# A change to a kernel

A Trainium2 kernel in Tile. Each change is traced through the code before it is run; then its result is given, and at the end why.

## The inputs

From the reference program:

~~~python
D_MODEL = 1024
BATCH = 1
SEQ = 512
DEPTH = 1
HG_HEADS = 4
HG_HD = 128
HG_WIDTH = HG_HEADS * HG_HD
HG_CHUNK = 64
NSA_HEADS = 8
NSA_KV_HEADS = 2
NSA_HD = 64
NSA_GROUP = NSA_HEADS // NSA_KV_HEADS
NSA_WIDTH = NSA_HEADS * NSA_HD
NSA_KV_WIDTH = NSA_KV_HEADS * NSA_HD
N_BRANCH = 3
CMP_BLOCK = 32
CMP_STRIDE = 16
CMP_HIDDEN = 256
SLC_BLOCK = 64
SLC_TOPK = 16
SLC_Q_CHUNK = 64
WIN = 512
WIN_Q_BLOCK = 128
MIX_WIDTH = HG_WIDTH + NSA_WIDTH
ROPE_DIM = NSA_HD // 4
ROPE_THETA = 500000.0
D_FF = 2816
CONV_W = 3
EPS = 1e-6
NEG = -1e30
IN_SIZES = [HG_WIDTH] * 4 + [NSA_WIDTH] + [NSA_KV_WIDTH] * 6 + [N_BRANCH * NSA_HEADS]
IN_COLS = sum(IN_SIZES)
kernel_name = "hymba_hgrn2_nsa_convffn_adaln"
_drawn_inputs = setup_inputs
def setup_inputs(seed: int = 0) -> dict:
    key = jax.random.key(seed)
    ks = jax.random.split(key, 24)
    f32 = jnp.float32
    def nrm(k, shape, s):
        return jax.random.normal(k, shape, f32) * s
    return {
        "x": nrm(ks[0], (BATCH, SEQ, D_MODEL), 1.0),
        "c": nrm(ks[1], (BATCH, D_MODEL), 1.0),
        "positions": (jnp.arange(SEQ, dtype=jnp.int32)[None]
                      + jax.random.randint(ks[2], (BATCH, 1), 0, 4096, dtype=jnp.int32)),
        "w_ada": nrm(ks[3], (DEPTH, D_MODEL, 6 * D_MODEL), D_MODEL ** -0.5),
        "b_ada": nrm(ks[4], (DEPTH, 6 * D_MODEL), 0.02),
        "norm1_g": 1.0 + nrm(ks[5], (DEPTH, D_MODEL), 0.02),
        "w_in": nrm(ks[6], (DEPTH, D_MODEL, IN_COLS), D_MODEL ** -0.5),
        "lb_logits": nrm(ks[7], (DEPTH + 1, HG_WIDTH), 1.0),
        "hg_norm_g": 1.0 + nrm(ks[8], (DEPTH, HG_HD), 0.02),
        "q_norm_g": 1.0 + nrm(ks[9], (DEPTH, NSA_HD), 0.02),
        "k_norm_g": 1.0 + nrm(ks[10], (DEPTH, N_BRANCH, NSA_HD), 0.02),
        "pe_cmp": nrm(ks[11], (DEPTH, 2, CMP_BLOCK, NSA_HD), 0.02),
        "w_cmp1": nrm(ks[12], (DEPTH, 2, CMP_BLOCK * NSA_HD, CMP_HIDDEN), (CMP_BLOCK * NSA_HD) ** -0.5),
        "w_cmp2": nrm(ks[13], (DEPTH, 2, CMP_HIDDEN, NSA_HD), CMP_HIDDEN ** -0.5),
        "w_out": nrm(ks[14], (DEPTH, MIX_WIDTH, D_MODEL), MIX_WIDTH ** -0.5),
        "norm2_g": 1.0 + nrm(ks[15], (DEPTH, D_MODEL), 0.02),
        "w_up": nrm(ks[16], (DEPTH, D_MODEL, 2 * D_FF), D_MODEL ** -0.5),
        "conv_w": nrm(ks[17], (DEPTH, CONV_W, 2 * D_FF), CONV_W ** -0.5),
        "conv_b": nrm(ks[18], (DEPTH, 2 * D_FF), 0.02),
        "w_down": nrm(ks[19], (DEPTH, D_FF, D_MODEL), D_FF ** -0.5),
    }
def setup_inputs(seed=0):
    import zlib
    import numpy as np
    out = dict(_drawn_inputs(seed))
    spreads = {}
    factors = {'norm1_g': 6.484,
     'hg_norm_g': 8.0,
     'q_norm_g': 8.0,
     'k_norm_g': 8.0,
     'pe_cmp': 64.0,
     'norm2_g': 17.031,
     'conv_b': 19.956}
    for name, (base, spread) in spreads.items():
        noise = np.random.default_rng([zlib.crc32(name.encode()), seed]).standard_normal(out[name].shape)
        drawn = base * np.exp(spread * noise) if base else spread * noise
        out[name] = __import__('jax').numpy.asarray(drawn.astype(out[name].dtype))
    for name, factor in factors.items():
        out[name] = (out[name] * factor).astype(out[name].dtype)
    return out
~~~

## The kernel

This version passes the check below. Parts that the changes do not touch are left out, as marked.

~~~python
from contextlib import ExitStack
import numpy as np
import concourse.bass as bass
import concourse.tile as tile
from concourse import mybir
from concourse._compat import with_exitstack
F32 = mybir.dt.float32
F32R = mybir.dt.float32r
BF16 = mybir.dt.bfloat16
I32 = mybir.dt.int32
AF = mybir.ActivationFunctionType
ALU = mybir.AluOpType
AX = mybir.AxisListType
PSUM = bass.MemoryType.PSUM
P = 128
T = 512
NT = T // P
D = 1024
KT = D // P
FF = 2816
NFF = FF // P
EPS = 1e-6
NEG = -1e30
HD = 64
NCMP = 31
LEVELS = (1, 2, 4, 8, 16, 32, 64)
C_IDENT = 0
C_LMASK = 128
C_CMASK = C_LMASK + 64 * len(LEVELS)
C_CAUS = C_CMASK + NT * 32
C_BLK = C_CAUS + P
C_INV = C_BLK + 4
C_ANY = C_INV + 8
C_COLS = C_ANY + NT
ROPE_INV = [1.0, 0.1939227432012558, 0.03760603070259094, 0.007292664609849453,
# ... lines 36 to 54 left out
    return c
@with_exitstack
def hybrid_layer_kernel(ctx: ExitStack, tc: tile.TileContext, d: dict, out: bass.AP, dbg=None):
    nc = tc.nc
    ve, sc, gp, pe, sp = nc.vector, nc.scalar, nc.gpsimd, nc.tensor, nc.sync
    cst = ctx.enter_context(tc.tile_pool(name="cst", bufs=1))
    gran = ctx.enter_context(tc.tile_pool(name="gran", bufs=32))
    wp = ctx.enter_context(tc.tile_pool(name="wp", bufs=2))
    tp = ctx.enter_context(tc.tile_pool(name="tp", bufs=2))
    sm = ctx.enter_context(tc.tile_pool(name="sm", bufs=4))
    psum = ctx.enter_context(tc.tile_pool(name="psum", bufs=8, space=PSUM))
    ctx.enter_context(tc.manual_schedule())
    uid = [0]
    def nm(s):
        uid[0] += 1
        return f"{s}_{uid[0]}"
    def G(shape, dt=F32, s="g"):
        return gran.tile([P] + list(shape), dt, tag="g", name=nm(s))
    def PS(s="ps"):
        return psum.tile([P, 512], F32, tag="b", name=nm(s))
    def TMP(shape, dt=F32, tag="tmp"):
        n = 1
        for a in shape[1:]:
            n *= a
        if n > 256:
            return tp.tile(shape, dt, tag="t2", name=nm(tag), bufs=8)
        return tp.tile(shape, dt, tag="t1", name=nm(tag), bufs=4)
    def SM(shape, tag, dt=F32):
        return sm.tile(shape, dt, tag=tag, name=nm(tag))
    def f32(ap):
        return ap.bitcast(F32)
    def split(hi, lo, src, eng=None):
        sc.copy(hi, src)
        (eng or ve).tensor_tensor(lo, src, f32(hi), ALU.subtract)
    def mm3(o, ah, al, bh, bl, start, stop):
        pe.matmul(o, ah, bh, start=start, stop=False, skip_group_check=True)
        pe.matmul(o, ah, bl, start=False, stop=False, skip_group_check=True)
        pe.matmul(o, al, bh, start=False, stop=stop, skip_group_check=True)
    def dump(name, ap):
        if dbg is not None:
            o = nc.dram_tensor("dbg_" + name, ap.shape, F32, kind="ExternalOutput").ap()
            sp.dma_start(o, f32(ap))
            dbg.append(name)
    def emit(*streams):
        st = [[0, max(n, 1), g] for g, n in streams]
        while st:
            e = min(st, key=lambda e: e[0] / e[1])
            e[0] += 1
            try:
                next(e[2])
            except StopIteration:
                st.remove(e)
    def chain(*gens):
        for g in gens:
            yield from g
    x_view = d["x"].rearrange("b (i p) c -> p (b i) c", p=P)
    ada_view = d["w_ada"].rearrange("b (k p) c -> p (b k) c", p=P)
    win_view = d["w_in"].rearrange("b (k p) c -> p (b k) c", p=P)
    wo_view = d["w_out"].rearrange("b (k p) c -> p (b k) c", p=P)
    wu_view = d["w_up"].rearrange("b (k p) c -> p (b k) c", p=P)
    wd_view = d["w_down"].rearrange("b (k p) c -> p (b k) c", p=P)
    w1_view = d["w_cmp1"].rearrange("b v (m p) c -> p (b v) m c", p=P)
    out_view = out.rearrange("b (i p) c -> p (b i) c", p=P)
    def load(name, shape, *pieces):
        return name, shape, pieces
    def cols256(name, view, col, k0=0, nk=KT):
        return load(name, [nk, 256], (slice(None), view[:, k0:k0 + nk, col:col + 256]))
    loads = [load("q0", [4, 512], (slice(None), win_view[:, 0:4, 2048:2560])),
             load("q4", [4, 512], (slice(None), win_view[:, 4:8, 2048:2560])),
             cols256("ks", win_view, 2816), cols256("kw", win_view, 3072)]
    loads.append(cols256("hq0", win_view, 0))
    for k0 in (0, 4):
        loads.append(load(f"a{k0}", [4, 280], ((slice(None), slice(None), slice(0, 256)),
                                               win_view[:, k0:k0 + 4, 2560:2816]),
                          ((slice(None), slice(None), slice(256, 280)), win_view[:, k0:k0 + 4, 3328:3352])))
    loads += [cols256("hf1", win_view, 768), cols256("hq1", win_view, 256)]
    loads += [load(f"w1{m}", [2, 4, 256], *[((slice(None), b), w1_view[:, b, 4 * m:4 * m + 4, :])
                                            for b in range(2)]) for m in range(4)]
    loads += [cols256(f"hv{p}", win_view, 1024 + 256 * p) for p in range(2)]
    loads += [cols256(f"hg{p}", win_view, 1536 + 256 * p) for p in range(2)]
    loads += [cols256(f"on{q}", wo_view, 256 * q, 4, 4) for q in range(4)]
    loads += [load(f"oh{r}", [2, D], (slice(None), wo_view[:, 2 * r:2 * r + 2])) for r in range(2)]
    for f in range(NFF):
        loads.append(load(f"up{f}", [2, KT, P], *[((slice(None), s), wu_view[:, :, s * FF + f * P:s * FF + (f + 1) * P])
                                                  for s in range(2)]))
    for half in range(2):
        for k0 in range(0, NFF, 4):
            nk = min(4, NFF - k0)
            loads.append(load(f"dn{half}_{k0}", [nk, 512],
                              (slice(None), wd_view[:, k0:k0 + nk, half * 512:half * 512 + 512])))
    issued = []
    def issue():
        if len(issued) < len(loads):
            name, shape, pieces = loads[len(issued)]
            raw = wp.tile([P] + shape, F32, tag="raw", name=nm("raw"))
            for sl, src in pieces:
                sp.dma_start(raw[sl], src)
            issued.append(raw)
    taken = [0]
    def take(name):
        i = taken[0]
        assert loads[i][0] == name, (loads[i][0], name)
        while len(issued) < min(i + 2, len(loads)):
            issue()
        taken[0] += 1
        return issued[i]
    def parts(raw, eng=None):
        hi = wp.tile(list(raw.shape), F32R, tag="whi", name=nm("whi"))
        lo = wp.tile(list(raw.shape), F32R, tag="wlo", name=nm("wlo"))
        split(hi, lo, raw, eng)
        return hi, lo
    ahead = []
    def piece():
        name, _, _ = loads[taken[0] - 1] if ahead_raw else loads[taken[0]]
        if not ahead_raw:
            raw = take(name)
            if name.startswith(("hq", "hf")):
                ahead_raw.extend(raw[:, :, j * P:(j + 1) * P] for j in range(2))
            elif name.startswith("up"):
                ahead_raw.extend(raw[:, s] for s in range(2))
            elif raw.shape[1] == 4 and raw.shape[2] == 256:
                ahead_raw.append(raw)
            else:
                n = raw.shape[1] // 2 if raw.shape[2] == 256 else 2
                ahead_raw.extend(raw[:, a:a + n] for a in range(0, raw.shape[1], n))
        second = name.startswith("up") and len(ahead_raw) == 1
        ahead.append(parts(ahead_raw.pop(0), gp if second else None))
    ahead_raw = []
    def next_parts(more=True):
        if not ahead:
            piece()
        w = ahead.pop(0)
        if more:
            piece()
        return w
    crow = cst.tile([8, P], F32, name="crow")
    sp.dma_start(crow, d["c"].rearrange("b (k p) -> (b k) p", p=P))
    cb = cst.tile([P, C_COLS], F32, name="cb")
    sc.dma_start(cb, d["consts"])
    ident = cb[:, C_IDENT:C_IDENT + P]
    vrow = cst.tile([72, P], F32, name="vrow")
    sc.dma_start(vrow[0:48], d["b_ada"].rearrange("b (k p) -> (b k) p", p=P))
    sc.dma_start(vrow[48:56], d["norm1_g"].rearrange("b (k p) -> (b k) p", p=P))
    sc.dma_start(vrow[56:64], d["norm2_g"].rearrange("b (k p) -> (b k) p", p=P))
    sc.dma_start(vrow[64:72], d["lb_logits"].rearrange("b (k p) -> (b k) p", p=P))
    ada = []
    def load_ada():
        k = len(ada)
        r = []
        for s in range(2):
            t = G([KT, P], s="ada")
            sp.dma_start(t, ada_view[:, :, s * D + k * P:s * D + (k + 1) * P])
            r.append(t)
        ada.append(r)
    load_ada()
    xs = []
    for i in range(NT):
        xi = G([D], s="x")
        sp.dma_start(xi, x_view[:, i, :])
        xs.append(xi)
    raw_f = []
    def load_f():
        r = len(raw_f)
        t = G([4, 256], s="rawf")
        sp.dma_start(t, win_view[:, 4 * r:4 * r + 4, 512:768])
        raw_f.append(t)
    issue()
    load_f()
# ... lines 223 to 226 left out
    posi = cst.tile([P, NT], I32, name="posi")
    sp.dma_start(posi, d["positions"].rearrange("b (i p) -> p (b i)", p=P))
    gains = cst.tile([P, 4, HD], F32, name="gains")
    sp.dma_start(gains[:, 0], d["q_norm_g"][0].partition_broadcast(P))
    sp.dma_start(gains[:, 1:4], d["k_norm_g"][0].partition_broadcast(P))
    ones = cst.tile([P, P], F32, name="ones")
    ve.memset(ones, 1.0)
    mhalf = cst.tile([P, 16], F32, name="mhalf")
# ... lines 235 to 237 left out
    csig = cst.tile([P, 8], F32, name="csig")
    sc.activation(csig, vps[:, 0:8], AF.Tanh, scale=0.5)
    cs = cst.tile([P, 8], F32, name="cs")
# ... lines 241 to 243 left out
    vt = cst.tile([P, 72], F32, name="vt")
    ve.tensor_copy(vt, vps[:, 8:80])
    bsc1 = cst.tile([P, 8], F32, name="bsc1")
    ve.tensor_scalar(bsc1, vt[:, 8:16], 1.0, None, ALU.add)
    ss1 = cst.tile([P, NT], F32, name="ss1")
    rs1 = cst.tile([P, NT], F32, name="rs1")
    def rstd(o, s, scale, eps):
        n = s.shape[-1]
        ve.tensor_scalar(o, s, scale, eps, ALU.mult, ALU.add)
        gp.tensor_tensor(o, o, mhalf[:, 0:n], ALU.pow)
    xnT = [G([2, T], s="xnT") for _ in range(4)]
    def xn_flip(i):
        for half in range(2):
            ps = PS()
            for k in range(4):
                kk = half * 4 + k
                pe.transpose(ps[:, k * P:(k + 1) * P], xs[i][:, kk * P:(kk + 1) * P], ident)
            for e in range(2):
                src = ps[:, e * 256:e * 256 + 256].rearrange("p (k t) -> p k t", k=2)
                ve.tensor_copy(xnT[2 * half + e][:, :, i * P:(i + 1) * P], src)
    a1 = cst.tile([P, 8], F32, name="a1")
    sh1 = cst.tile([P, 8], F32, name="sh1")
    hT = []
    def ada_dve(k):
        raw = ada[k][1]
        for j in range(6):
            c = cs[:, j:j + 1]
            if j < 2:
                ve.tensor_scalar(raw[:, j], raw[:, j], c, None, ALU.mult)
            else:
                ve.scalar_tensor_tensor(raw[:, j % 2], raw[:, j], c, raw[:, j % 2], ALU.mult, ALU.add)
        raw = ada[k][0]
# ... lines 276 to 279 left out
    def ada_pe(k, adc):
        raw = ada[k][0]
        if k == 0:
            for j in range(KT):
                pe.matmul(adc[:, 0:1], raw[:, j], cs[:, j:j + 1], start=(j == 0), stop=(j == KT - 1))
        else:
            for j in range(2):
                pe.matmul(adc[:, 0:1], raw[:, j], ones[:, 0:1], start=(j == 0), stop=(j == 1))
        raw = ada[k][1]
        for j in (6, 7):
            pe.matmul(adc[:, 1:2], raw[:, j], cs[:, j:j + 1], start=(j == 6), stop=False)
        for j in range(2):
            pe.matmul(adc[:, 1:2], raw[:, j], ones[:, 0:1], start=False, stop=(j == 1))
    def h_tile(k, adc):
        ve.tensor_tensor(sh1[:, k:k + 1], adc[:, 0:1], vt[:, k:k + 1], ALU.add)
        ve.scalar_tensor_tensor(a1[:, k:k + 1], adc[:, 1:2], bsc1[:, k:k + 1], vt[:, 48 + k:49 + k],
                                ALU.add, ALU.mult)
        h = G([2, T], F32R, s="hT")
        xk = xnT[k // 2][:, k % 2]
        sc.activation(xk, xk, AF.Identity, bias=sh1[:, k:k + 1], scale=a1[:, k:k + 1])
        split(h[:, 0], h[:, 1], xk)
        hT.append(h)
    def first_weights(k):
        if k % 4 == 0:
            rq[0] = take(f"q{k}") if k else issued[0]
            if k == 0:
                taken[0] = 1
        w = G([2, 512], F32R, s="wq")
        split(w[:, 0], w[:, 1], rq[0][:, k % 4])
        if k % 2 == 0:
            wf[0] = G([2, 2, 256], F32R, s="wf")
            split(wf[0][:, 0], wf[0][:, 1], raw_f[k // 4][:, k % 4:k % 4 + 2])
        return w, wf[0]
# ... lines 313 to 353 left out
    identr = cst.tile([P, P], F32R, name="identr")
    identb = cst.tile([P, P], BF16, name="identb")
    causb = cst.tile([P, P], BF16, name="causb")
# ... lines 357 to 359 left out
    bsc2 = cst.tile([P, 8], F32, name="bsc2")
    ve.tensor_scalar(bsc2, vt[:, 32:40], 1.0, None, ALU.add)
    lbv = cst.tile([P, 4], F32, name="lbv")
    ve.tensor_tensor(lbv, vt[:, 64:68], vt[:, 68:72], ALU.subtract)
    sc.activation(lbv, lbv, AF.Tanh, scale=0.5)
    fc1 = cst.tile([P, 4], F32, name="fc1")
    ve.tensor_scalar(fc1, lbv, 0.25, 0.75, ALU.mult, ALU.add)
    fc2 = cst.tile([P, 4], F32, name="fc2")
    ve.tensor_scalar(fc2, lbv, -0.25, 0.25, ALU.mult, ALU.add)
    fc2n = cst.tile([P, 4], F32, name="fc2n")
    ve.tensor_scalar(fc2n, fc2, -1.0, None, ALU.mult)
    def proj_tok(res, more=True):
        a = [PS("pt") for _ in range(2)]
        for r in range(2):
            hi, lo = next_parts(more or r == 0)
            for i in range(NT):
                sl = slice(i * P, (i + 1) * P)
                o = a[i // 2][:, i % 2 * 256:i % 2 * 256 + 256]
                for kk in range(4):
                    k = 4 * r + kk
                    mm3(o, hT[k][:, 0, sl], hT[k][:, 1, sl], hi[:, kk], lo[:, kk],
                        k == 0 and i % 2 == 0, k == KT - 1)
                if r == 1 and i % 2:
                    res(i // 2, a[i // 2])
                yield
    def proj_T(res, more=True):
        for j in range(2):
            a = PS("pT")
            hi, lo = next_parts(more or j == 0)
            for k in range(KT):
                mm3(a, hi[:, k], lo[:, k], hT[k][:, 0], hT[k][:, 1], k == 0, k == KT - 1)
                if k % 2 == 1:
                    if k == KT - 1:
                        res(j, a)
                    yield
    sn = cst.tile([P, NT, 8], F32, name="sn")
    co = cst.tile([P, NT, 8], F32, name="co")
    ctab = G([NT, 4, HD], s="ctab")
    stab = cst.tile([P, NT, 4, 16], F32, name="stab")
    hgg = cst.tile([P, P], F32, name="hgg")
    sp.dma_start(hgg, d["hg_norm_g"][0].partition_broadcast(P))
    def rope_tables():
# ... lines 402 to 404 left out
        posf = cst.tile([P, NT], F32, name="posf")
        ve.tensor_copy(posf, posi)
        ang = cst.tile([P, NT, 8], F32, name="ang")
        ve.tensor_tensor(ang, posf.unsqueeze(2).to_broadcast([P, NT, 8]),
                         cb[:, C_INV:C_INV + 8].unsqueeze(1).to_broadcast([P, NT, 8]), ALU.mult)
        rnd = cst.tile([P, NT, 8], F32, name="rnd")
        MAGIC = 12582912.0
# ... lines 412 to 414 left out
        for bits in (11, 11, 11):
            e = np.floor(np.log2(abs(rest)))
            q = 2.0 ** (e - bits + 1)
            v = np.floor(rest / q) * q
            pieces.append(float(v))
            rest -= v
        pieces.append(float(np.float32(rest)))
        for m in (2048.0, 1.0):
            ve.tensor_scalar(rnd, ang, float(np.float32(1.0 / (two_pi * m))), MAGIC, ALU.mult, ALU.add)
# ... lines 424 to 442 left out
    def prep(u):
# ... lines 444 to 453 left out
        if n1 is not None:
# ... lines 455 to 465 left out
            for a in range(t1):
# ... lines 467 to 469 left out
                ve.tensor_tensor(dst[:, a, :, :, 0:16], dst[:, a, :, :, 0:16],
                                 rt[:, a].unsqueeze(2).to_broadcast([P, g1, dup, 16]), ALU.add)
            n1.append(dst)
        cur = None
        if u is not None:
# ... lines 475 to 479 left out
        pend[:] = [cur, n1, n2]
    def preps(*units):
        for u in units:
            prep(u)
            yield
    HG = [[None] * 3 for _ in range(2)]
    def hg_forget(pr, j, a):
        h = 2 * pr + j
        if j == 0:
            HG[pr][0] = G([2, T], s="hgT")
            HG[pr][1] = G([2, T], s="hgK")
        th = TMP([P, T])
        sc.activation(th, a, AF.Tanh, scale=0.5)
        ve.tensor_scalar(HG[pr][0][:, j], th, fc2[:, h:h + 1], fc1[:, h:h + 1], ALU.mult, ALU.add)
        ve.tensor_scalar(HG[pr][1][:, j], th, fc2n[:, h:h + 1], fc2[:, h:h + 1], ALU.mult, ALU.add)
    def hg_query(pr, j, a):
        if j == 0:
            HG[pr][2] = G([2, T], s="hgQ")
        th = TMP([P, T])
        sc.activation(th, a, AF.Tanh, scale=0.5)
        ve.scalar_tensor_tensor(HG[pr][2][:, j], th, 1.0, a, ALU.add, ALU.mult)
    for j in range(2):
        hg_forget(0, j, accf[j])
    QS = []
    def q_unit(i):
        def split_q(n):
            qr = n[2][:, 0, :, 0]
            qhl = G([8, 2, HD], F32R, s="qhl")
            split(qhl[:, :, 0, :], qhl[:, :, 1, :], qr)
            n.append(qhl)
        def flip_q(n):
            qs = G([8, P], F32R, s="qs")
            for half in range(2):
                ps = PS()
                for h in range(4):
                    pe.matmul(ps[:, h * P:(h + 1) * P], n[3][:, half * 4 + h].rearrange("p a e -> p (a e)"),
                              identr, start=True, stop=True)
                sc.copy(qs[:, half * 4:half * 4 + 4], ps.rearrange("p (h t) -> p h t", h=4))
            QS.append(qs)
        return accq[i].rearrange("p (a h e) -> p a h e", a=1, e=HD), i, 0, 1, split_q, flip_q
    KK = {}
    VV = G([NT, 2, 2, HD], s="VV")
    kva = {}
    def kv_unit(b, hb):
        a = kva[b, hb].rearrange("p (i kv g e) -> p i kv g e", i=2, kv=2, g=2)
        def copy_v(n):
            sc.copy(VV[:, 2 * hb:2 * hb + 2, b], a[:, :, 1])
            if not KK:
                for g in range(2):
                    for e in range(2):
                        KK[g, e] = G([NT, 2, P], F32R, s="KK")
        def flip_k(n):
            kd = n[2]
            ps = PS()
            for g in range(2):
                for t in range(2):
                    pe.transpose(ps[:, (2 * g + t) * P:(2 * g + t + 1) * P],
                                 kd[:, t, g].rearrange("p a e -> p (a e)"), ident)
            sl = slice(2 * hb, 2 * hb + 2)
            for g in range(2):
                split(KK[g, 0][:, sl, b], KK[g, 1][:, sl, b],
                      ps[:, g * 256:g * 256 + 256].rearrange("p (t n) -> p t n", t=2))
        return a[:, :, 0], 2 * hb, 2 + b, 2, copy_v, flip_k
    gates = cst.tile([P, NT, 24], F32, name="gates")
    kv2 = G([2, 2, 256], s="kv2")
    acca = []
    def proj_a():
        acca.extend(PS("acca") for _ in range(NT))
        for a in range(0, KT, 2):
            hi, lo = next_parts()
            for b in range(2):
                k = a + b
                for i in range(NT):
                    sl = slice(i * P, (i + 1) * P)
                    mm3(acca[i][:, 0:280], hT[k][:, 0, sl], hT[k][:, 1, sl], hi[:, b], lo[:, b],
                        k == 0, k == KT - 1)
                yield
    def a_unit(i):
        def copy_vg(n):
            th = SM([P, 24], "gth")
            sc.activation(th, acca[i][:, 256:280], AF.Tanh, scale=0.5)
            ve.tensor_scalar(gates[:, i], th, 0.5, 0.5, ALU.mult, ALU.add)
            vd = TMP([P, 2, 2, HD], tag="vd")
            sc.copy(vd, acca[i][:, P:2 * P].rearrange("p (g e) -> p g e", e=HD).unsqueeze(2)
                    .to_broadcast([P, 2, 2, HD]))
            n.append(vd)
        def flip_kv(n):
            ps = PS()
            for b in range(2):
                for g in range(2):
                    q = b * 2 + g
                    src = n[3][:, g] if b else n[2][:, 0, g]
                    pe.transpose(ps[:, q * P:(q + 1) * P], src.rearrange("p a e -> p (a e)"), ident)
            pv = ps.rearrange("p (q u two) -> p q u two", q=4, two=2)
            kv = kv2.rearrange("p b g u -> p (b g) u")
            ve.tensor_copy(kv[0:64, :, i * 64:(i + 1) * 64], pv[0:64, :, :, 0])
            sc.copy(kv[64:128, :, i * 64:(i + 1) * 64], pv[64:128, :, :, 1])
        return acca[i][:, 0:P].rearrange("p (a g e) -> p a g e", a=1, e=HD), i, 1, 2, copy_vg, flip_kv
    def put(dct, key):
        def f(hb, a):
            dct[key, hb] = a
        return f
# ... lines 582 to 586 left out
    for r in range(2):
        sp.dma_start(w2[:, :, r], w2_view[:, 0])
    sp.dma_start(w2[:, :, 2], w2_view[:, 1])
    pet = cst.tile([P, 32], F32, name="pet")
    KC = cst.tile([P, 2, 2, 32], F32R, name="KC")
    BD = cst.tile([P, 2, 4, HD], F32, name="BD")
    FL = []
    cps = []
    def cmp_flat():
        ps = PS()
        pe.transpose(ps[:, 0:32], perow, ident[0:32, 0:32])
        ve.tensor_copy(pet, ps[:, 0:32])
        for b in range(2):
            f = G([16, 2, 32], s="flat")
            gp.memset(f[:, :, :, 31:32], 0.0)
            for g in range(2):
                for m2 in range(2):
                    src = kv2[:, b, g, 8 * m2:8 * m2 + 248].rearrange("p (n m) -> p m n", m=8)
                    (gp if g else ve).tensor_tensor(f[:, 8 * m2:8 * m2 + 8, g, 0:31], src,
                                                    pet[:, b * 16 + 8 * m2:b * 16 + 8 * m2 + 8].unsqueeze(2)
                                                    .to_broadcast([P, 8, 31]), ALU.add)
            FL.append(f)
        cps.append(PS("cps"))
    def cmp_hidden(mq):
        w1 = take(f"w1{mq}")
        for m in range(4):
            for b in range(2):
                mm = 4 * mq + m
                pe.matmul(cps[0][64 * b:64 * b + 64, 0:256], FL[b][:, mm].rearrange("p g n -> p (g n)"),
                          w1[:, b, m], start=(mm == 0), stop=(mm == 15))
            yield
    def cmp_out():
        cth = TMP([P, 256], tag="cth")
        sc.activation(cth, cps[0][:, 0:256], AF.Tanh, scale=0.5)
        chs = TMP([P, 256], tag="chs")
        ve.scalar_tensor_tensor(chs, cth, 1.0, cps[0][:, 0:256], ALU.add, ALU.mult)
        yield
        ps = PS()
        for k in range(2):
            pe.transpose(ps[:, k * P:(k + 1) * P], chs[:, k * P:(k + 1) * P], ident)
        chT = TMP([P, 2, 64], tag="chT")
        chV = TMP([P, 2, 2, 4, 32], tag="chV")
        pv = ps[:, 0:256].rearrange("p (k b g n) -> p k b g n", k=2, b=2, g=2)
        ve.tensor_scalar(chT.rearrange("p k (g n) -> p k g n", g=2), pv[:, :, 0], 0.5, None, ALU.mult)
        for k in range(2):
            for g in range(2):
                ve.tensor_scalar(chV[:, k, g], pv[:, k, 1, g].unsqueeze(1).to_broadcast([P, 4, 32]), 0.5,
                                 None, ALU.mult)
        yield
        ps = PS()
        for k in range(2):
            pe.matmul(ps[:, 0:64], w2[:, k, 0:2].rearrange("p a e -> p (a e)"), chT[:, k], start=(k == 0),
                      stop=(k == 1))
        for g in range(2):
            o = ps[:, 64 + g * HD:64 + (g + 1) * HD]
            for k in range(2):
                pe.matmul(o, chV[:, k, g].rearrange("p r n -> p (r n)"), w2[:, k, 2],
                          start=(k == 0), stop=(k == 1))
        split(KC[:, :, 0], KC[:, :, 1], ps[:, 0:64].rearrange("p (g n) -> p g n", g=2))
        for g in range(2):
            ve.tensor_tensor(BD[:, g], ps[:, 64 + g * HD:64 + (g + 1) * HD].unsqueeze(1).to_broadcast([P, 4, HD]),
                             cb[:, C_BLK:C_BLK + 4].unsqueeze(2).to_broadcast([P, 4, HD]), ALU.mult)
        yield
    mixN = [None] * NT
    oTs = {}
    def attn_units():
        us = []
        for i in range(NT):
            for h in range(8):
                us += [(i, h, (0, 1))] if i < 2 else [(i, h, (0,)), (i, h, (1,))]
            us.append((i, None, None))
        return us
    def cmp_scores(i):
        ps = PS("S")
        for h in range(8):
            g = h // 4
            pe.matmul(ps[:, h * 64:h * 64 + 64], QS[i][:, h], KC[:, g], start=True, stop=True)
        pv = ps.rearrange("p (h e n) -> p h e n", h=8, e=2)
        s3 = TMP([P, 8, 32], tag="sc3")
        ve.tensor_tensor(s3, pv[:, :, 0],
                         cb[:, C_CMASK + 32 * i:C_CMASK + 32 * i + 32].unsqueeze(1)
                         .to_broadcast([P, 8, 32]), ALU.add)
        ve.tensor_tensor(s3, pv[:, :, 1], s3, ALU.add)
        mx = SM([P, 8], "cmx")
        ve.tensor_reduce(mx, s3, AX.X, ALU.max)
        ve.tensor_tensor(s3, s3, mx.unsqueeze(2).to_broadcast([P, 8, 32]), ALU.subtract)
        sc.activation(s3, s3, AF.Exp)
        return s3
    def cmp_norm(i, s3):
        su = SM([P, 8], "csu")
        ve.tensor_reduce(su, s3, AX.X, ALU.add)
        ve.reciprocal(su, su)
        gv = gates[:, i].rearrange("p (h b) -> p h b", b=3)
        ve.scalar_tensor_tensor(su, su, cb[:, C_ANY + i:C_ANY + i + 1], gv[:, :, 0], ALU.mult, ALU.mult)
        ve.tensor_tensor(s3, s3, su.unsqueeze(2).to_broadcast([P, 8, 32]), ALU.mult)
    def scores(u):
        i, h, bs = u
        if h is None:
            return cmp_scores(i)
        g, W, n = h // 4, (i + 1) * P, len(bs)
        ps = PS("S")
        o = ps[:, 0:n * W].rearrange("p (b j t) -> p j b t", b=n, t=P)
        bsl = slice(bs[0], bs[0] + n)
        pe.matmul(o, QS[i][:, h], KK[g, 0][:, 0:i + 1, bsl], start=True, stop=False)
        pe.matmul(o, QS[i][:, h], KK[g, 1][:, 0:i + 1, bsl], start=False, stop=False)
        pe.matmul(o[:, i], identb, causb.unsqueeze(1).to_broadcast([P, n, P]), start=False, stop=True)
        mx = SM([P, 2], "mx")
        ve.tensor_reduce(mx[:, 0:n], ps[:, 0:n * W].rearrange("p (b w) -> p b w", b=n), AX.X, ALU.max,
                         negate=True)
        pt = TMP([P, 512], tag="pt")
        su = SM([P, 2], "su")
        for e in range(n):
            sl = slice(e * W, (e + 1) * W)
            sc.activation(pt[:, sl], ps[:, sl], AF.Exp, bias=mx[:, e:e + 1], accum_out=su[:, e:e + 1])
        return pt, su
    def weigh(u, st):
        i, h, bs = u
        if h is None:
            cmp_norm(i, st)
            return st
        pt, su = st
        W, n = (i + 1) * P, len(bs)
        gv = gates[:, i].rearrange("p (h b) -> p h b", b=3)
        ve.reciprocal(su[:, 0:n], su[:, 0:n])
        ve.tensor_tensor(su[:, 0:n], su[:, 0:n], gv[:, h, 1 + bs[0]:1 + bs[0] + n], ALU.mult)
        for e, b in enumerate(bs):
            sl = slice(e * W, (e + 1) * W)
            if b:
                sc.activation(pt[:, sl], pt[:, sl], AF.Copy, scale=su[:, e:e + 1])
            else:
                ve.tensor_scalar(pt[:, sl], pt[:, sl], su[:, e:e + 1], None, ALU.mult)
        return pt
    def flip(u, pt):
        i, h, bs = u
        ps = PS("F")
        n = 2 if h is None else len(bs) * (i + 1)
        src = pt.rearrange("p h n -> p (h n)") if h is None else pt
        for j in range(n):
            pe.transpose(ps[:, j * P:(j + 1) * P], src[:, j * P:(j + 1) * P], ident)
        pT = TMP([P, n * P], tag="pT")
        sc.copy(pT, ps[:, 0:n * P])
        return pT
    def values(u, pT):
        i, h, bs = u
        if h is None:
            for pr in range(4):
                g = pr // 2
                pe.matmul(oTs[i][:, pr],
                          BD[:, g, 2 * (pr % 2):2 * (pr % 2) + 2].rearrange("p a e -> p (a e)"),
                          pT[:, g * P:(g + 1) * P], start=False, stop=(pr == 3), skip_group_check=True)
            m = G([2, 4, P], F32R, s="mixN")
            split(m[:, 0], m[:, 1], oTs[i])
# ... lines 739 to 743 left out
        for e, b in enumerate(bs):
            for j in range(i + 1):
                q = e * (i + 1) + j
                pe.matmul(oTs[i][r:r + 64, h // 2], VV[:, j, b, g], pT[:, q * P:(q + 1) * P],
                          start=(h < 2 and b == 0 and j == 0), stop=False, skip_group_check=True)
    def attention():
        us = attn_units()
        n = len(us)
        st = {}
        for s in range(n + 3):
            if s < n:
                st[s] = scores(us[s])
            if 0 <= s - 1 < n:
                st[s - 1] = weigh(us[s - 1], st[s - 1])
            yield
            if 0 <= s - 2 < n:
                st[s - 2] = flip(us[s - 2], st[s - 2])
            yield
            if 0 <= s - 3:
                values(us[s - 3], st.pop(s - 3))
    A1 = [None]
    def hg_levels(pr, res):
        TT, KS, QP = HG[pr]
        AD = G([2, NT, P], s="hgA")
        for j in range(2):
# ... lines 769 to 773 left out
            ve.tensor_tensor(AD[:, j], ps.rearrange("p (i t) -> p i t", i=NT),
                             ident.unsqueeze(1).to_broadcast([P, NT, P]), ALU.mult)
        (gp if pr else ve).tensor_tensor(QP, QP, TT, ALU.mult)
        tot = TT
        yield
        L = 1
        while L < T:
# ... lines 781 to 798 left out
            elif L == P:
# ... lines 800 to 808 left out
                sc.copy(A1[0][:, pr], ps.rearrange("p (j a t) -> p j a t", j=2, a=2))
            else:
                A2 = G([2, 2, 2, P], s="hgA2")
                for j in range(2):
# ... lines 813 to 819 left out
            if 2 * L < T:
# ... lines 821 to 826 left out
                ve.tensor_tensor(kv[:, :, :, 0, :], kv[:, :, :, 0, :],
                                 tv[:, :, :, 1].unsqueeze(3).to_broadcast([P, 2, nb, L]), ALU.mult)
                nt = TMP([P, 2, 256] if nb > 128 else [P, 2, 128], tag="hgtot")
                ve.tensor_tensor(nt[:, :, 0:nb], tv[:, :, :, 0], tv[:, :, :, 1], ALU.mult)
                tot = nt
# ... lines 832 to 834 left out
    HV = [None] * 2
    HGT = [None] * 2
    def hg_value_out(pr):
        def f(hb, a):
            if hb == 0:
                HV[pr] = G([NT, 256], s="hv")
            sc.copy(HV[pr][:, 2 * hb:2 * hb + 2], a.rearrange("p (i c) -> p i c", i=2))
        return f
    def hg_gate_out(pr):
        def f(hb, a):
            if hb == 0:
                HGT[pr] = G([NT, 256], s="hgt")
            th = TMP([P, T])
            sc.activation(th, a, AF.Tanh, scale=0.5)
            ve.scalar_tensor_tensor(th, th, 1.0, a, ALU.add, ALU.mult)
            gp.tensor_tensor(HGT[pr][:, 2 * hb:2 * hb + 2].rearrange("p i (h e) -> p (i h) e", h=2),
                             th.rearrange("p (h e) -> p h e", h=4),
                             hgg.unsqueeze(1).to_broadcast([P, 4, P]), ALU.mult)
        return f
# ... lines 854 to 857 left out
    def hg_mix(i):
        ps = PS("hgo")
        for h in range(4):
# ... lines 861 to 863 left out
            if i % 2:
                blocks.append((i - 1, A1_[:, j, i // 2]))
            if i >= 2:
                blocks += [(0, A2[:, j, 0, i - 2]), (1, A2[:, j, 1, i - 2])]
# ... lines 868 to 871 left out
        sc.activation(sq, ps, AF.Square)
        s = SM([P, 8], "hss")
        ve.tensor_reduce(s[:, 0:4], sq.rearrange("p (h e) -> p h e", h=4), AX.X, ALU.add)
        r = SM([P, 8], "hrs")
        rstd(r[:, 0:4], s[:, 0:4], 1.0 / P, 4.0 * EPS)
        on = TMP([P, 4, P], tag="on")
        ve.tensor_tensor(on, ps.rearrange("p (h e) -> p h e", h=4),
                         r[:, 0:4].unsqueeze(2).to_broadcast([P, 4, P]), ALU.mult)
        for pr in range(2):
            ve.tensor_tensor(on[:, 2 * pr:2 * pr + 2], on[:, 2 * pr:2 * pr + 2],
                             HGT[pr][:, i].rearrange("p (h e) -> p h e", h=2), ALU.mult)
        ons[i] = on
    def hg_flip(i):
        on = ons.pop(i)
        ps = PS()
        for h in range(4):
            pe.transpose(ps[:, h * P:(h + 1) * P], on[:, h], ident)
        m = G([2, 4, P], F32R, s="mixH")
        split(m[:, 0], m[:, 1], ps.rearrange("p (h t) -> p h t", h=4))
        mixH[i] = m
    ada_last = []
    def ada_half(s, q, row):
        acc = wp.tile([P, 512], F32, tag="adacc", name=nm("adacc"), bufs=2)
        c0 = s * D + q * 512
        if row:
            gp.memset(acc, 0.0)
            sp.dma_start(acc[0:1], d["b_ada"][:, c0:c0 + 512])
        for r in range(4):
            raw = wp.tile([P, 2, 512], F32, tag="araw", name=nm("araw"), bufs=1)
            sp.dma_start(raw, ada_view[:, 2 * r:2 * r + 2, c0:c0 + 512])
            for e in range(2):
                c = cs[:, 2 * r + e:2 * r + e + 1].to_broadcast([P, 512])
                first = not row and r + e == 0
                gp.tensor_tensor(acc if first else raw[:, e], raw[:, e], c, ALU.mult)
                if not first:
                    gp.tensor_tensor(acc, acc, raw[:, e], ALU.add)
                if r == 2 and e == 1 and ada_last:
                    ada_last.pop(0)()
                yield
        return acc
    def ada_rows(s, res):
        for q in range(2):
            acc = yield from ada_half(s, q, True)
            def last(acc=acc, q=q):
                ps = PS()
                pe.matmul(ps, ones, acc, start=True, stop=True)
                sc.copy(res[:, q * 512:(q + 1) * 512], ps)
            ada_last.append(last)
    def ada_cols(s, dst, bias, gain=None):
        for q in range(2):
            acc = yield from ada_half(s, q, False)
            def last(acc=acc, q=q):
                ps = PS()
                for k in range(4):
                    pe.matmul(ps[:, k:k + 1], acc[:, k * P:(k + 1) * P], ones[:, 0:1], start=True, stop=True)
                sl = slice(4 * q, 4 * q + 4)
                ve.tensor_tensor(dst[:, sl], ps[:, 0:4], bias[:, sl], ALU.add)
                if gain is not None:
                    ve.tensor_tensor(dst[:, sl], dst[:, sl], gain[:, sl], ALU.mult)
            ada_last.append(last)
    a2 = cst.tile([P, 8], F32, name="a2")
    sh2 = cst.tile([P, 8], F32, name="sh2")
    gt1 = G([D], s="gt1")
    adas = chain(ada_cols(3, sh2, vt[:, 24:32]), ada_cols(4, a2, bsc2, vt[:, 56:64]), ada_rows(2, gt1))
    def part(g, n):
        for _ in range(n):
            if next(g, g) is g:
                return
            yield
    emit((proj_tok(put(kva, 0)), 8), (preps(*[q_unit(i) for i in range(NT)]), 4))
    emit((proj_tok(put(kva, 1)), 8), (preps(kv_unit(0, 0), kv_unit(0, 1), None), 4), (part(adas, 4), 4))
    emit((proj_T(lambda j, a: hg_query(0, j, a)), 8), (preps(kv_unit(1, 0), kv_unit(1, 1), None), 4), (part(adas, 4), 4))
    emit((proj_a(), 8), (preps(None, None), 3), (part(adas, 4), 4))
    emit((proj_T(lambda j, a: hg_forget(1, j, a)), 8), (preps(*[a_unit(i) for i in range(NT)]), 4), (part(adas, 3), 3))
    emit((proj_T(lambda j, a: hg_query(1, j, a), more=False), 8), (preps(None, None, None), 4), (part(adas, 3), 3))
    cmp_flat()
    attn = attention()
    lev0 = hg_levels(0, As[0])
    lev1 = hg_levels(1, As[1])
    dense = chain(proj_tok(hg_value_out(0)), proj_tok(hg_value_out(1)), proj_tok(hg_gate_out(0)),
                  proj_tok(hg_gate_out(1)))
    emit((part(attn, 14), 14), (chain(*[cmp_hidden(m) for m in range(4)], cmp_out()), 20), (part(lev0, 8), 8),
         (part(adas, 2), 2))
    emit((attn, 96), (dense, 33), (lev0, 33), (lev1, 41), (adas, 32))
    while ada_last:
        ada_last.pop(0)()
    x1 = []
    accn = {}
    def out_nsa(q):
        hi, lo = next_parts(q < 3)
        cols = slice(256 * q, 256 * q + 256)
        xin = wp.tile([P, NT, 256], F32, tag="xin", name=nm("xin"), bufs=1)
        sp.dma_start(xin, x_view[:, :, cols])
        for b in range(2):
            a = PS("on")
            for t in range(2):
                m = mixN[2 * b + t]
                for k in range(4):
                    mm3(a[:, t * 256:t * 256 + 256], m[:, 0, k], m[:, 1, k], hi[:, k], lo[:, k],
                        k == 0, k == 3)
            tt = TMP([P, 2, 256])
            ve.tensor_tensor(tt, a.rearrange("p (i c) -> p i c", i=2),
                             gt1[:, cols].unsqueeze(1).to_broadcast([P, 2, 256]), ALU.mult)
            for t in range(2):
                if q == 0:
                    x1.append(G([D], s="x1"))
                gp.tensor_tensor(x1[2 * b + t][:, cols], xin[:, 2 * b + t], tt[:, t], ALU.add)
    wo = []
    def out_weights(r):
        raw = take(f"oh{r}")
        for e in range(2):
            hi = G([2, 512], F32R, s="woh")
            lo = G([2, 512], F32R, s="wol")
            split(hi, lo, raw[:, e].rearrange("p (c n) -> p c n", n=512))
            wo.append((hi, lo))
    h2T = []
    ss2 = cst.tile([P, NT], F32, name="ss2")
    rs2 = cst.tile([P, NT], F32, name="rs2")
    hxs = {}
    def out_hg(i):
        m = mixH[i]
        dump(f"mixN{i}", mixN[i])
        dump(f"mixH{i}", m)
        for half in range(2):
            cols = slice(half * 512, half * 512 + 512)
            a = PS("oh")
            for k in range(4):
                mm3(a, m[:, 0, k], m[:, 1, k], wo[k][0][:, half], wo[k][1][:, half], k == 0, k == 3)
            tt = TMP([P, T])
            ve.tensor_tensor(tt, a, gt1[:, cols], ALU.mult)
            ve.tensor_tensor(x1[i][:, cols], x1[i][:, cols], tt, ALU.add)
        sq = TMP([P, D], BF16, tag="sq")
        sc.activation(sq, x1[i], AF.Square, accum_out=ss2[:, i:i + 1])
        rstd(rs2[:, i:i + 1], ss2[:, i:i + 1], 1.0 / D, EPS)
        hx = G([D], s="hx")
        ve.tensor_scalar(hx, x1[i], rs2[:, i:i + 1], None, ALU.mult)
        hxs[i] = hx
        dump(f"x1{i}", x1[i])
    def h2_flip(i):
        hx = hxs.pop(i)
        if not h2T:
            h2T.extend((G([2, T], F32R, s="h2h"), G([2, T], F32R, s="h2l")) for _ in range(KT // 2))
        sl = slice(i * P, (i + 1) * P)
        for half in range(2):
            ps = PS()
            for k in range(4):
                kk = half * 4 + k
                pe.transpose(ps[:, k * P:(k + 1) * P], hx[:, kk * P:(kk + 1) * P], ident)
            t = TMP([P, 4, P], tag="h2t")
            for k in range(4):
                kk = half * 4 + k
                sc.activation(t[:, k], ps[:, k * P:(k + 1) * P], AF.Identity, bias=sh2[:, kk:kk + 1],
                              scale=a2[:, kk:kk + 1])
            for e in range(2):
                hi, lo = h2T[2 * half + e]
                split(hi[:, :, sl], lo[:, :, sl], t[:, 2 * e:2 * e + 2])
    cv = cst.tile([P, 176], F32, name="cv")
    def conv_weights():
        cw = d["conv_w"].rearrange("b j (k p) -> (b j k) p", p=P)
        cbv = d["conv_b"].rearrange("b (k p) -> (b k) p", p=P)
        for r in range(2):
            crw = TMP([88, P], tag="crow")
            if r == 0:
                sp.dma_start(crw, cw[0:88])
            else:
                sp.dma_start(crw[0:44], cw[88:132])
                sp.dma_start(crw[44:88], cbv)
# ... lines 1039 to 1055 left out
    gT = []
    us = {}
    ys = {}
    wts = {}
    def up_mm(st, sl, n=1):
        if st not in us:
            us[st] = PS("u")
            if st > 1:
                wts[st] = next_parts()
        hi, lo = wts[st]
        for k in range(KT):
            mm3(us[st][:, sl], hi[:, k], lo[:, k], h2T[k // 2][0][:, k % 2, sl], h2T[k // 2][1][:, k % 2, sl], k == 0,
                k == KT - 1)
    def up_post(st):
        f, s = divmod(st, 2)
        u = us.pop(st)
        c = s * NFF + f
        y = TMP([P, T], tag="y")
# ... lines 1074 to 1079 left out
        else:
            gp.tensor_tensor(ys[0], ys[0], y, ALU.mult)
            if f < NFF - 1:
                g = G([2, T], F32R, s="gT") if f < NFF - 2 else wp.tile([P, 2, T], F32R, tag="araw", name="g20", bufs=1)
                g = (g[:, 0], g[:, 1])
            else:
                g = (TMP([P, T], F32R, tag="ghi"), TMP([P, T], F32R, tag="glo"))
            split(g[0], g[1], ys[0])
            gT.append(g)
    gt2 = wp.tile([P, D], F32, tag="xin", name="gt2", bufs=1)
    ada2 = ada_rows(5, gt2)
# ... lines 1091 to 1093 left out
    conv_weights()
    wts[0] = next_parts(False)
    out_hg(1)
    h2_flip(0)
    wts[1] = next_parts(False)
    out_hg(2)
    h2_flip(1)
# ... lines 1101 to 1117 left out
    for half in range(2):
        for k0 in range(0, NFF, 4):
            for a in range(0, min(4, NFF - k0), 2):
                steps.append((half, k0, a))
    up_post(nst - 2)
    up_post(nst - 1)
    accs = None
    for n, (half, k0, a) in enumerate(steps):
# ... lines 1126 to 1128 left out
        last = k0 + a + 2 == NFF
        order = [(i, b) for i in range(NT) for b in range(2)] if last else [(i, b) for b in range(2) for i in range(NT)]
        for i, b in order:
            k = k0 + a + b
# ... lines 1133 to 1140 left out
_INS = ["x", "c", "positions", "w_ada", "b_ada", "norm1_g", "w_in", "lb_logits", "hg_norm_g", "q_norm_g",
        "k_norm_g", "pe_cmp", "w_cmp1", "w_cmp2", "w_out", "norm2_g", "w_up", "conv_w", "conv_b", "w_down"]
def kernel(**inputs):
    import concourse.bacc as bacc
    from concourse.bass_utils import run_bass_kernel_spmd
    nc = bacc.Bacc("TRN2", target_bir_lowering=False, num_devices=1)
    arrays, d = {}, {}
    for name in _INS + ["consts"]:
        a = shape_constants() if name == "consts" else np.ascontiguousarray(inputs[name])
        arrays[f"in_{name}"] = a
        d[name] = nc.dram_tensor(f"in_{name}", a.shape, mybir.dt.from_np(a.dtype), kind="ExternalInput").ap()
    out = nc.dram_tensor("out_x", (1, T, D), F32, kind="ExternalOutput").ap()
# ... lines 1153 to 1157 left out
~~~

## The check

Each version is built for the chip and then run in the instruction-level simulator with its race detector on. The run must end, and the outputs must be finite and agree with the reference within bounds. A version can fail by a data race, a semaphore race, a deadlock, NaN or inf, wrong values, a read of memory that it has not written, or a refusal by the build. The simulator fills memory that was never written with NaN and refuses most reads of bytes that still belong to an earlier tile. Tile gives a tile its slot at its first write; tiles of one tag take their slots in the order in which the code first writes them, while other ready work may be reordered; a deadlock over slots is found when the kernel is built.

## Change 1, to the kernel above

~~~diff
--- before.py
+++ after.py
@@ -122,14 +122,14 @@
     loads = [load("q0", [4, 512], (slice(None), win_view[:, 0:4, 2048:2560])),
              load("q4", [4, 512], (slice(None), win_view[:, 4:8, 2048:2560])),
              cols256("ks", win_view, 2816), cols256("kw", win_view, 3072)]
-    loads.append(cols256("hq0", win_view, 0))
     for k0 in (0, 4):
         loads.append(load(f"a{k0}", [4, 280], ((slice(None), slice(None), slice(0, 256)),
                                                win_view[:, k0:k0 + 4, 2560:2816]),
                           ((slice(None), slice(None), slice(256, 280)), win_view[:, k0:k0 + 4, 3328:3352])))
-    loads += [cols256("hf1", win_view, 768), cols256("hq1", win_view, 256)]
+    loads += [cols256("hq0", win_view, 0), cols256("hf1", win_view, 768)]
     loads += [load(f"w1{m}", [2, 4, 256], *[((slice(None), b), w1_view[:, b, 4 * m:4 * m + 4, :])
                                             for b in range(2)]) for m in range(4)]
+    loads += [cols256("hq1", win_view, 256)]
     loads += [cols256(f"hv{p}", win_view, 1024 + 256 * p) for p in range(2)]
     loads += [cols256(f"hg{p}", win_view, 1536 + 256 * p) for p in range(2)]
     loads += [cols256(f"on{q}", wo_view, 256 * q, 4, 4) for q in range(4)]
@@ -654,7 +654,8 @@
         for i in range(NT):
             for h in range(8):
                 us += [(i, h, (0, 1))] if i < 2 else [(i, h, (0,)), (i, h, (1,))]
-            us.append((i, None, None))
+            if i:
+                us += [(j, None, None) for j in ((0, 1) if i == 1 else (i,))]
         return us
     def cmp_scores(i):
         ps = PS("S")
@@ -939,20 +940,19 @@
                 return
             yield
     emit((proj_tok(put(kva, 0)), 8), (preps(*[q_unit(i) for i in range(NT)]), 4))
-    emit((proj_tok(put(kva, 1)), 8), (preps(kv_unit(0, 0), kv_unit(0, 1), None), 4), (part(adas, 4), 4))
-    emit((proj_T(lambda j, a: hg_query(0, j, a)), 8), (preps(kv_unit(1, 0), kv_unit(1, 1), None), 4), (part(adas, 4), 4))
-    emit((proj_a(), 8), (preps(None, None), 3), (part(adas, 4), 4))
-    emit((proj_T(lambda j, a: hg_forget(1, j, a)), 8), (preps(*[a_unit(i) for i in range(NT)]), 4), (part(adas, 3), 3))
-    emit((proj_T(lambda j, a: hg_query(1, j, a), more=False), 8), (preps(None, None, None), 4), (part(adas, 3), 3))
-    cmp_flat()
+    emit((proj_tok(put(kva, 1)), 8), (preps(kv_unit(0, 0), kv_unit(0, 1), None), 3), (part(adas, 4), 4))
+    emit((proj_a(), 8), (preps(kv_unit(1, 0), kv_unit(1, 1), None, None), 4), (part(adas, 4), 4))
     attn = attention()
     lev0 = hg_levels(0, As[0])
     lev1 = hg_levels(1, As[1])
     dense = chain(proj_tok(hg_value_out(0)), proj_tok(hg_value_out(1)), proj_tok(hg_gate_out(0)),
                   proj_tok(hg_gate_out(1)))
-    emit((part(attn, 14), 14), (chain(*[cmp_hidden(m) for m in range(4)], cmp_out()), 20), (part(lev0, 8), 8),
-         (part(adas, 2), 2))
-    emit((attn, 96), (dense, 33), (lev0, 33), (lev1, 41), (adas, 32))
+    emit((proj_T(lambda j, a: hg_query(0, j, a)), 8), (preps(*[a_unit(i) for i in range(NT)]), 4), (part(adas, 4), 4))
+    emit((proj_T(lambda j, a: hg_forget(1, j, a), more=False), 8), (preps(None, None, None), 6), (part(attn, 10), 10), (part(adas, 3), 3))
+    cmp_flat()
+    emit((chain(*[cmp_hidden(m) for m in range(4)], cmp_out()), 20), (part(attn, 16), 16), (part(lev0, 8), 8), (part(adas, 3), 3))
+    emit((proj_T(lambda j, a: hg_query(1, j, a)), 8), (part(attn, 12), 12), (part(lev0, 8), 8), (part(adas, 3), 3))
+    emit((attn, 72), (dense, 33), (lev0, 25), (lev1, 41), (adas, 32))
     while ada_last:
         ada_last.pop(0)()
     x1 = []
~~~

### Trace

1. The diff, hunk by hunk.
   - `loads`: `hq0` moves behind `a0`, `a4`. `hq1` moves behind `w10..w13`. Tags `raw`, `whi`, `wlo` (2 buffers each).
   - `attn_units`: the compressed unit of i=0 moves behind the heads of i=1. Touches `oTs`, `QS`, `KC`, tags `t1`, `t2`, and PSUM tag `b`.
   - Emits: `proj_a` comes earlier, one `None` prep is dropped, attention starts before `cmp_flat`, and the `hq1` projection follows `cmp_out`. Touches PSUM (8 banks), `g` (32 slots), `t1` (4), `t2` (8).

2. Does each `take(name)` meet its entry? The new list runs q0, q4, ks, kw, a0, a4, hq0, hf1, w10..w13, hq1, hv0.
   - `proj_tok(put(kva, 0))` pops ks twice, and its last `piece()` takes kw. The second call ends by taking a0.
   - `proj_a` makes four `next_parts()` calls. They consume the two halves each of a0 and a4, and the last call takes hq0.
   - `proj_T` on hq0 ends by taking hf1.
   - `proj_T` on hf1 has `more=False`, so `next_parts(more or j == 0)` at j=1 prefetches nothing. `ahead` and `ahead_raw` are then empty.
   - `cmp_hidden` takes w10..w13. The hq1 `proj_T` finds `if not ahead: piece()`, takes hq1, and ends by taking hv0, which `dense` needs.
   - All asserts hold.

3. Can the two `raw` slots jam? `take(i)` issues load i+1, which needs the slot of i-1. At `take("w10")` the slot for w11 is that of hf1, both halves of which were already split. At `take("hq1")`, hv0 takes w13's slot, and the `cmp_hidden` chain ended in the previous emit. No later reader of i-1 remains, and no prefetch competes with the w1 takes.

4. Prep pipeline. `pend[:] = [cur, n1, n2]` gives a unit three later stages. `split_q` reads `n[2]`, appended in the n1 stage, and `flip_q` reads `n[3]`. So the copy hook falls two preps after a unit and the flip three (the start of `prep` is partly left out). The new order is q×4, k00, k01, N, k10, k11, N, N, a0..a3, N, N, N.
   - The last q flip lands in emit 2.
   - The k11 flip lands at a0 in emit 4.
   - The a3 flip lands at the last N of emit 5.
   - `QS`, `KK`, `VV` are therefore complete before emit 5 runs `scores`. `kv2` is complete before `cmp_flat()`, since `emit` drains its streams.

5. Are `gates` written before `weigh` reads them? Emit 5 advances `attn` 10 times: s=0..4, weighing units 0..3, all i=0. The a0 hook ran at a2 in emit 4. Units of i=1 are weighed only from s=9, in emit 6, after all gates are written. Closed.

6. Does `cmp_scores(0)` read an unwritten `KC`? Units 0–7 are i=0, 8–15 are i=1, 16 and 17 are the compressed ones; 52 units in all. Trip s begins at advance 2s+1, so unit 16 is scored at advance 33. Emits 5 and 6 end at 10+16=26. `cmp_out` runs entirely in emit 6, writing `KC` by `split(KC[:, :, 0], ...)` and then `BD`. Unit 16 falls in emit 7 (27..38). Closed by `part(attn, 16)`.

7. Two output accumulators. `values` indexes `oTs[i]`, so i=0 and i=1 have separate tiles. The allocation lines are left out. `start=(h < 2 and b == 0 and j == 0)` clears the whole bank in the quadrants written, as the Trainium skill's PSUM page states; two live tiles of the bank-sized tag `b` are different banks, so i=1's starts do not clear i=0's bits. The compressed matmuls with `start=False` still follow all heads of their own i.

8. PSUM banks, worst place: emit 3. When `proj_a` first writes four `acca`, `kva[1,0]` and `kva[1,1]` are live, and `kva[0,1]` still awaits its copy hook at the k10 prep. That is 7. The k00 flip in the same prep makes 8 of 8. After that prep 6 remain, and the ada tile or the next flip adds one. A ninth is not needed. Emit 4 has at most 4 `acca`, one `pT`, one flip and one ada tile. In emits 6 and 7 the two `oTs` plus `cps` or `pT` leave room, because score and flip banks are consumed in the same call. Emit 8 starts with 2 `oTs` plus 2 `pt`, leaving four for transients.

9. Tag `t1` with two adjacent compressed units. At advance 38 the flip of 16 holds `s3` of 16 and 17 and a `pT`: three. With `hg_levels`' running `tot`, that is four of 4. The last `nt` creation of lev0 in emit 7 (5/8, before the flip at 11/12) sees one `s3`, old and new `tot`: three. At advance 40 the flip of 17 holds `s3` 17 and two `pT`, plus `tot`: four. The remaining body of `hg_levels` is left out; its other temporaries are not guessed. The old order also reached three here (`s3` of unit 8 with two 256-wide `pT` of i=0), beside the same lev0. lev1's first small `nt`, at L=2, comes no earlier than its third advance (2/41), when only one `pT` is left of the pair.

10. Emit 5 and `t1`: does `vd` meet attention's `pT`? The three `None` preps run at ratios 0, 1/6 and 2/6, while the first flip is at 5/10. `vd` is gone by then. In emit 6, `cmp_out` begins at 16/20, while the last i=0 `values` is at 12/16, so its small tiles do not meet the 256-wide `pT`.

11. Tag `t2`: i=1 attention holds four across yields and five at a flip. Adding `chV` and one lev0 `tot` gives seven of 8. The `th` of `proj_T` is made and consumed inside one call.

12. Tag `g`: around emit 6 there are 8 `hT`, 4 `QS`, 4 `KK`, `VV`, `kv2`, `wpe`, 3+2 `HG`, 2 `FL`, one `hgA`: 27 of 32. In emit 8 lev0 and attention are at or ahead of their earlier progress, so `QS[i]` and the pr 0 tiles free no later against the unchanged `dense` and `lev1`. An early `mixN` replaces a freed `QS`.

13. Do the level generators see their inputs? `TT, KS, QP = HG[pr]` runs at the first advance. lev0 starts in emit 6, after hq0 in emit 4. lev1 starts in emit 8, after hf1 (emit 5) and hq1 (emit 7).

14. Weighing. Names, load order and first reads all close. The arithmetic of each unit is unchanged. The riskiest new access is `cmp_scores(0)` on `KC`, closed by step 6; the tightest resources are the 8 banks of emit 3 and the 4 `t1` slots, both filled but not exceeded by the printed lines. Forecast: the version passes, with residual doubt on unseen `hg_levels` temporaries.

Verdict before the run: it passes the check (chance of passing: 82 in 100).

### Result

The version passed the check.

## Why change 1 passed

A near version read memory that it had not written, or went out of bounds:

~~~text
RuntimeError: Attempt to read data for sbuf tensor KC_681 (id: 99) accessed memory that's uninitialized
~~~

From that version to this one:

~~~diff
--- before.py
+++ after.py
@@ -655,5 +655,6 @@
             for h in range(8):
                 us += [(i, h, (0, 1))] if i < 2 else [(i, h, (0,)), (i, h, (1,))]
-            us.append((i, None, None))
+            if i:
+                us += [(j, None, None) for j in ((0, 1) if i == 1 else (i,))]
         return us
     def cmp_scores(i):
~~~

The easiest break was `KC`: `cmp_scores(i)` reads `KC[:, g]`, and its only printed writer is the `split` near the end of `cmp_out()`.

The attention stream now starts before `cmp_flat()`. Trip s issues `scores(us[s])` at advance 2s+1. The two emits up to the end of `cmp_out()` give `attn` 10 and 16 advances, 26 in all.

The changed `attn_units` puts (0, None, None) after the heads of i=1, at index 16. It is scored at advance 33, in the next emit, after `KC` is written. `emit` drains `cmp_out()` first.

In the near version `us.append((i, None, None))` put that unit at index 8, scored at advance 17. That is the seventh of the 16 advances sharing an emit with `cmp_out()`, at ratio 6/16. The `KC` write comes on the 19th resume of its stream, at 18/20. The score matmul was therefore emitted before any write. The message names uninitialized `KC_681`; it does not name the reader, likely that matmul.

The deciding rule comes from the check and the message: most reads of never-written SBUF are refused, this one among them. The order comes from the code. Delaying i=0 keeps its sums sound, since `oTs[0]` and `oTs[1]` are separately indexed and the unit still follows all heads of i=0.

The trace in hindsight. The forecast was right. Step 6 decided it: index 16, advance 33, against 26 advances before the next emit. Its closing credit, `part(attn, 16)`, is only half: the near version has the same counts, and the move to index 16 is what clears them. One clause of step 8 is false, on the safe side: it lets an ada tile into the counts of emits 3 and 4, but the first `ada_last.pop(0)()` comes at the 14th advance of `adas`, in emit 5.

Steps 4, 7, 8, 9, 11 and 12 lean on left-out lines of `prep`, `values` and `hg_levels`; the slot counts there are partly guesses. The pass settles that the build found no slot deadlock and that the simulator refused no unwritten read. It does not confirm those exact counts, and nothing about a chip run was shown (not run).

To carry over. When a consumer stream is started earlier than the code that writes one of its operands, count its advances to the first read of that operand and compare them with the emit in which the write is issued.
